# A change to a kernel

A Trainium2 kernel in raw Bass. Each change is traced through the code before it is run; then its result is given, and at the end why.

## The inputs

From the reference program:

~~~python
D_MODEL = 1024
BATCH = 1
SEQ = 512
DEPTH = 1
DEC_BATCH = 8
DEC_SEQ = 1
PAST_LEN = 1024
PAGE_SIZE = 128
POOL_WIDTH = 256
POOL_WINDOWS = (2, 4, 8, 16)
POOL_GROUPS = len(POOL_WINDOWS)
POOL_GROUP_DIM = POOL_WIDTH // POOL_GROUPS
POOL_BUF = max(POOL_WINDOWS) - 1
ATTN_HEADS = 6
HEAD_DIM = 64
ATTN_WIDTH = ATTN_HEADS * HEAD_DIM
DILATED = ((128, 1), (512, 4), (2048, 16))
ATTN_REACH = max(w for w, _ in DILATED)
ATTN_BLOCK = 128
CONV_WIDTH = D_MODEL - POOL_WIDTH - ATTN_WIDTH
CONV_KERNEL = 31
CONV_BUF = CONV_KERNEL - 1
MIX_WIDTH = POOL_WIDTH + ATTN_WIDTH + CONV_WIDTH
IN_PROJ_WIDTH = POOL_WIDTH + 3 * ATTN_WIDTH + 2 * CONV_WIDTH
N_EXPERTS = 32
TOP_K = 4
D_EXPERT = D_MODEL
SWIGLU_ALPHA = 1.702
SWIGLU_LIMIT = 7.0
MOE_BLOCK = 128
DEEPNORM_ALPHA = (2 * DEPTH) ** 0.25
DEEPNORM_BETA = (8 * DEPTH) ** -0.25
LN_EPS = 1e-5
kernel_name = "hymba_pool_dilated_conformer_moe_step"
~~~

The reference program's inputs, by name, type and shape:

~~~text
x_prompt: float32 [1, 512, 1024]
x_sample: float32 [8, 1, 1024]
state_pool: float32 [1, 8, 15, 256]
state_conv: float32 [1, 8, 30, 384]
cache_attn_k: float32 [1, 8, 1024, 6, 64]
cache_attn_v: float32 [1, 8, 1024, 6, 64]
w_in: float32 [1, 1024, 2176]
pool_w: float32 [1, 4, 64, 64]
pool_scale: float32 [1, 256]
conv_w: float32 [1, 31, 384]
conv_b: float32 [1, 384]
conv_ln_g: float32 [1, 384]
conv_ln_b: float32 [1, 384]
w_o: float32 [1, 1024, 1024]
ln1_g: float32 [1, 1024]
ln1_b: float32 [1, 1024]
router_w: float32 [1, 1024, 32]
router_b: float32 [1, 32]
expert_w_in: float32 [1, 32, 1024, 2048]
expert_b_in: float32 [1, 32, 2048]
expert_w_out: float32 [1, 32, 1024, 1024]
expert_b_out: float32 [1, 32, 1024]
ln2_g: float32 [1, 1024]
ln2_b: float32 [1, 1024]
~~~

## The kernel

This version passes the check below. Parts that the changes do not touch are left out, as marked.

~~~python
import math
from contextlib import ExitStack
import numpy as np
import concourse.bass as bass
from concourse import mybir
F32 = mybir.dt.float32
BF16 = mybir.dt.bfloat16
F16 = mybir.dt.float16
I32 = mybir.dt.int32
U32 = mybir.dt.uint32
ALU = mybir.AluOpType
ACT = mybir.ActivationFunctionType
AX = mybir.AxisListType
P = 128
D = 1024
KT = D // P
SEQ = 512
NS = 8
R = SEQ + NS
HALF = R // 2
NT = SEQ // P
POOLW, ATTW, CONVW = 256, 384, 384
NH, HD = 6, 64
# ... lines 24 to 28 left out
PAST = 1024
DILATED = ((128, 1), (512, 4), (2048, 16))
NE, TOPK = 32, 4
FF = 1024
FT = FF // P
# ... lines 34 to 37 left out
CAP = 2 * P
NOVER = 8
NJ = NE + NOVER
PAD0 = R
NROW = R + CAP
FEW = P // 2
TWICE = 3 * CAP
# ... lines 45 to 66 left out
def constants():
# ... lines 68 to 83 left out
    b, h = np.divmod(np.arange(NS * NH), NH)
    put("spread", (b[None, :] == np.arange(NS)[:, None]))
    put("headof", (h[:, None] == np.arange(NH)))
# ... lines 87 to 89 left out
    hb = np.arange(NH * NS)
    put("diag", (h[:, None] == hb // NS) & (b[:, None] == hb % NS))
    put("pad", -(PAD0 + p[:, None] + P * np.arange(2)))
    put("part", np.tile(p[:, None], (1, NT + 1)))
    put("tile0", np.tile(P * np.arange(NT + 1), (P, 1)))
    put("exp", np.tile(np.arange(NE), (P, 1)))
    put("jobno", np.tile(np.arange(NOVER), (P, 1)))
    return c
def slot_ranks():
    few = np.concatenate([np.arange(FEW), np.arange(FEW), np.full(CAP - 2 * FEW, 4 * CAP)])
    return np.tile(np.append(np.arange(TWICE), few).astype(np.float16), (P, 1))
def prompt_bias():
    delta = np.arange(P)[:, None] + (NT - 1) * P - np.arange(SEQ)[None, :]
# ... lines 103 to 109 stand in the diff
STEP = {name: i for i, name in enumerate(STEPS)}
class Chain:
    def __init__(self, eng, sem, base=0):
        self.eng, self.sem, self.base, self.n = eng, sem, base, 0
    def mark(self, ins):
        self.n += 1
        ins.then_inc(self.sem, 1)
        return self.n
    def wait(self, n=None):
        self.eng.wait_ge(self.sem, self.base + (self.n if n is None else n))
    def do(self, ins):
        self.mark(ins)
        self.wait()
def layer(nc, xT, x_prompt, x_sample, pool_prefix, conv_prefix, state_pool, state_conv, cache_k, cache_v,
# ... lines 124 to 126 left out
    x1_dram = nc.dram_tensor("x1_rows", [R, D], F32).ap()
    acc_dram = nc.dram_tensor("acc_rows", [NROW, D], F32).ap()
    with ExitStack() as outer:
        def keep(name, shape, dt=F32):
            return outer.enter_context(nc.sbuf_tensor(name, shape, dt))
        def sem(name):
            return outer.enter_context(nc.semaphore(name))
        ring = keep("ring", [P, 6, 4096])
        cst = keep("cst", [P, NCONST])
        slot_rank = keep("slot_rank", [P, TWICE + CAP], F16)
        rankm = keep("rankm", [P, NT + 1, NE])
# ... lines 138 to 143 stand in the diff
            return cst[0:rows, lo:hi]
        chunk_in = [sem(f"chunk_in{c}") for c in range(6)]
        def load_chunk(eng, e, c):
            if c < 4:
                for g in range(2):
                    eng.dma_start(ring[:, c].rearrange("p (k a n) -> p k a n", k=KT, a=2)[:, :, g],
                                  e_in[bass.ds(e, 1), :, g * FF + 256 * c:g * FF + 256 * (c + 1)]
                                  .rearrange("o (k p) n -> p (o k) n", p=P)).then_inc(chunk_in[c], 16)
            else:
                eng.dma_start(ring[:, c].rearrange("p (k n) -> p k n", k=FT),
                              e_out[bass.ds(e, 1), :, 512 * (c - 4):512 * (c - 3)]
                              .rearrange("o (k p) n -> p (o k) n", p=P)).then_inc(chunk_in[c], 16)
        first_block(nc, locals())
        moe_block(nc, locals())
# ... lines 158 to 165 stand in the diff
    ATTN_IN = POOLW + 3 * ATTW
    def wcols(lo, hi):
        if lo >= ATTN_IN:
            return win[:, 0:KT * 2 * CONVW].rearrange("p (k n) -> p k n", k=KT)[:, :, lo - ATTN_IN:hi - ATTN_IN]
        return win[:, KT * 2 * CONVW:].rearrange("p (k n) -> p k n", k=KT)[:, :, lo:hi]
    pb = flat[:, 0:NH * SEQ].rearrange("p (h q) -> p h q", h=NH)
    sc0 = NH * SEQ
# ... lines 173 to 178 left out
    wo = flat[:, wo0:wo0 + KT * D].rearrange("p (k n) -> p k n", k=KT)
    kc0 = 6 * 4096 - NS * 2 * ATTW
    assert wo0 + KT * D <= kc0 and KT * PROJ <= kc0
    kc = flat[:, kc0:].rearrange("p (b t f) -> p b t f", b=NS, t=2)
    vc = kc
    with ExitStack() as ctx:
        def sb(name, shape, dt=F32):
            return ctx.enter_context(nc.sbuf_tensor(name, shape, dt))
        def bsem(name):
            return ctx.enter_context(nc.semaphore(name))
        xt = sb("xt", [P, KT, R])
        late = xt[:, :, :].rearrange("p k r -> p (k r)")
# ... lines 191 to 200 left out
        conv = sb("conv", [P, 3 * R + 3 * (CBUF + R) + 3 * R])
# ... lines 202 to 205 left out
        x1 = conv[:, 0:2 * D].rearrange("p (u n) -> p u n", u=2)
        bout = conv[0:NE, 2 * D:3 * D]
        accs = conv[:, 3 * D:4 * D]
        xtok = sb("xtok", [P, 2, D])
# ... lines 210 to 213 left out
        ppre = sb("ppre", [P, 2, NS, PBUF])
        cpre = sb("cpre", [P, 3, NS, CBUF])
        rw = sb("rw", [P, KT, NE])
# ... lines 217 to 224 stand in the diff
        dnew = sb("dnew", [NS, NH, NS])
        sn = sb("sn", [NS, NH])
        pool8 = sb("pool8", [P, 2, NS])
        conv8 = sb("conv8", [P, 3, NS])
        nsteps = NH * NT
# ... lines 230 to 234 left out
        topi = sb("topi", [P, 8], U32)
        tf = sb("tf", [P, 16])
        oh4 = sb("oh4", [P, TOPK, NE])
# ... lines 238 to 246 stand in the diff
            return chan[:, lo:hi]
        taps = chn("taps").rearrange("p (i k) -> p i k", i=3)
        pair = [ctx.enter_context(nc.psum_tensor(f"pair{i}", [P, 2, 512], F32)) for i in range(2)]
        bS = [ctx.enter_context(nc.psum_tensor(f"bS{i}", [P, 512], F32)) for i in range(2)]
# ... lines 251 to 253 left out
        ld = {k: bsem(f"ld_{k}") for k in
              "xt gate0 a0 gate1 a1 gate2 a2 k q v pool cst ranks chan pw ppre cpre rw rb kc vc pb wo l1 xr0 xr1 bout bin"
              .split()}
# ... lines 257 to 259 left out
        zero_made = bsem("zero_made")
# ... lines 261 to 285 left out
        pv_even = bsem("pv_even")
        x_scaled = bsem("x_scaled")
        x1_ready = bsem("x1_ready")
# ... lines 289 to 294 stand in the diff
        top_neg = bsem("top_neg")
        top_exp = bsem("top_exp")
        g_ready = bsem("gates_ready")
        gT_done = bsem("gT_done")
        gT_ready = bsem("gT_ready")
# ... lines 300 to 310 left out
        def rows(i):
            return P if i < NT else NS
# ... lines 313 to 316 left out
        def _(sp):
# ... lines 318 to 333 left out
            for lo, hi, t, step in ((0, P, 0, 1), (0, 96, 1, 4), (96, P, 1, 16)):
                first = {1: PAST - P, 4: 512, 16: 0}[step]
# ... lines 336 to 342 left out
            sp.dma_start(o["p_pool"][0, 0], st[0:keep_p, 0:POOLW]).then_inc(stored, 16)
            sp.dma_start(o["s_pool"][0, :, keep_p - 1], st[keep_p:keep_p + NS, 0:POOLW]).then_inc(stored, 16)
            sp.dma_start(o["p_conv"][0, 0], st[0:keep_c, POOLW:]).then_inc(stored, 16)
            sp.dma_start(o["s_conv"][0, :, keep_c - 1], st[keep_c:keep_c + NS, POOLW:]).then_inc(stored, 16)
# ... lines 347 to 366 left out
            for lo, hi, t, step in ((0, P, 0, 1), (0, 96, 1, 4), (96, P, 1, 16)):
                first = {1: PAST - P, 4: 512, 16: 0}[step]
# ... lines 369 to 384 left out
        def _(gp):
# ... lines 386 to 389 left out
            nc.gpsimd.memset(gates[:, :, :], 0.0).then_inc(zeroed, 1)
            def load_rows(i):
                src = x_prompt[0, i * P:(i + 1) * P] if i < NT else x_sample[:, 0]
                gp.dma_start(xtok[0:rows(i), i % 2], src).then_inc(ld[f"xr{i % 2}"], 16)
            for n in range(nsteps):
                gp.wait_ge(s_recip, n + 1)
                w = (n % NT + 1) * P
                if n == NS + 2:
                    gp.wait_ge(k_stored[0], 48)
                    gp.wait_ge(k_stored[1], 32)
                    gp.wait_ge(sn_done, 1)
# ... lines 401 to 404 left out
            gp.wait_ge(conv_out, 1)
            nc.gpsimd.memset(zero, 0.0).then_inc(zero_made, 1)
            gp.wait_ge(ld["l1"], 32)
            for i in range(NT + 1):
                m = rows(i)
                gp.wait_ge(x_scaled, i + 1)
# ... lines 411 to 414 left out
        def _(a):
# ... lines 416 to 464 left out
            for n in range(nsteps + 3):
# ... lines 466 to 477 left out
                if n >= 3:
# ... lines 479 to 486 left out
                    nc.scalar.activation(pt[:, h % 2, 0:i + 1, i * P:(i + 1) * P],
                                         bT[m % 2][:, 0:(i + 1) * P].rearrange("p (j q) -> p j q", q=P),
                                         ACT.Copy).then_inc(pt_done, 1)
# ... lines 490 to 495 left out
            nc.scalar.activation(ps48[:, :, :], bank("probs")[:, 0, 0:2 * NH * NS].rearrange("p (t c) -> p t c", t=2),
                                 ACT.Copy).then_inc(act, 1)
            evac("probs", dnew[:, :, :], bank("probs")[0:NS, 1, 0:NH * NS].rearrange("p (h b) -> p h b", h=NH))
            def ln1_root(i):
                a.wait_ge(var_ready, i + 1)
                nc.scalar.activation(mv[0:rows(i), 3:4], mv[0:rows(i), 1:2], ACT.Sqrt).then_inc(rstd_ready, 1)
            ln1_root(0)
            stepped(a, "sy")
            sy = bank("sy")[:, 0, 0:3 * 2 * NS].rearrange("p (g b j) -> p g b j", g=3, j=2)
# ... lines 505 to 510 stand in the diff
                a.dma_start(x1_dram[i * P:i * P + m], x1[0:m, i % 2]).then_inc(x1_sent[i % 2], 16)
                for q in range(2):
                    a.wait_ge(x1T_done, 2 * i + q + 1)
# ... lines 514 to 534 stand in the diff
        def _(pe):
            def begin(name):
                if STEP[name] >= 2:
                    pe.wait_ge(freed(name), STEP[name] // 2)
                return bank(name)
            def project(name, lo, waits):
                b = begin(name)
                for s in waits:
                    pe.wait_ge(*s)
                for h in range(2):
                    for k in range(KT):
                        mm = nc.tensor.matmul(b[:, h, 0:HALF], wcols(lo, lo + P)[:, k],
                                              xt[:, k, h * HALF:(h + 1) * HALF], start=k == 0, stop=k == KT - 1)
                mm.then_inc(pe_step, 1)
            c0 = POOLW + 3 * ATTW
            pe.wait_ge(ld["xt"], 32)
            for i in range(3):
                project(f"gate{i}", c0 + CONVW + i * P, [(ld[f"gate{i}"], 16)])
                project(f"a{i}", c0 + i * P, [(ld[f"a{i}"], 16)])
            for i in range(2):
                project(f"pool{i}", i * P, [(ld["pool"], 16)])
# ... lines 556 to 559 left out
            for f in range(2):
                nc.tensor.transpose(b[0:PBUF + NS, 0, f * P:(f + 1) * P], up[:, f, SEQ:PBUF + R], C("ident"))
            for f in range(3):
                mm = nc.tensor.transpose(b[0:CBUF + NS, 1, f * P:(f + 1) * P], u[:, f, SEQ:CBUF + R], C("ident"))
            mm.then_inc(pe_step, 1)
            for i in range(3):
                project(f"k{i}", POOLW + ATTW + i * P, [(ld["k"], 16)])
            def channel_sums(name, src, s):
                b = begin(name)
                pe.wait_ge(s, 1)
                for h in range(2):
                    for i in range(3):
                        mm = nc.tensor.matmul(b[:, h, 0:HALF], C("mean"), src[:, i, h * HALF:(h + 1) * HALF],
# ... lines 573 to 580 stand in the diff
            def pool_product(i):
                b = begin(f"pw{i}")
                for h in range(2):
# ... lines 584 to 587 left out
            channel_sums("var", sig, squared)
            pool_product(1)
            emptied(pe, "k2")
            emptied(pe, "q2")
            for name, src in (("ks", kT), ("qs", qT)):
                b = begin(name)
                for f in range(3):
                    mm = nc.tensor.transpose(b[0:NS, 0, f * P:(f + 1) * P], src[:, f, SEQ:R], C("ident"))
                mm.then_inc(pe_step, 1)
            pe.wait_ge(ld["v"], 16)
            def project_v(i):
                b = begin(f"v{i}")
                for k in range(KT):
                    mm = nc.tensor.matmul(b[0:rows(i), 0, 0:ATTW], xt[:, k, i * P:i * P + rows(i)],
                                          wcols(POOLW + 2 * ATTW, POOLW + 3 * ATTW)[:, k],
# ... lines 603 to 715 left out
            def expert_bias(i):
                m = rows(i)
                pe.wait_ge(g_ready, i + 1)
                if i >= 1:
                    pe.wait_ge(gT_ready, i)
                nc.tensor.transpose(bS[1][0:NE, 0:m], gates[0:m, i], C("ident", m)[:, 0:m]).then_inc(gT_done, 1)
                b = begin(f"bo{i}")
                pe.wait_ge(gT_ready, i + 1)
                for h in range(2):
                    mm = nc.tensor.matmul(b[0:m, h], gT[:, 0:m], bout[:, h * 512:(h + 1) * 512], start=True, stop=True)
                mm.then_inc(pe_step, 1)
            emptied(pe, "pw1")
# ... lines 728 to 736 left out
            for i in range(NT + 1):
                router(i)
                if i + 2 == NT:
# ... lines 740 to 746 stand in the diff
                    nc.tensor.matmul(bS[0][:, i * NE:(i + 1) * NE], C("tri" if j == i else "ones", rows(j)),
                                     memb[0:rows(j), j], start=j == 0, stop=j == i)
            for j in range(NT + 1):
# ... lines 750 to 755 stand in the diff
            ch = Chain(d, dve)
            d.wait_ge(zeroed, 4)
            def glu(i):
# ... lines 759 to 762 left out
            def conv_taps(i, lo, hi):
                for t in range(lo, hi):
                    ch.wait()
                    if t == 0:
                        ch.mark(V.tensor_scalar(cy[:, i, 0:SEQ], u[:, i, 0:SEQ], taps[:, i, 0:1], chn("cb")[:, i:i + 1],
                                                ALU.mult, ALU.add))
                    else:
                        ch.mark(V.scalar_tensor_tensor(cy[:, i, 0:SEQ], u[:, i, t:t + SEQ], taps[:, i, t:t + 1],
# ... lines 771 to 791 left out
            ch.wait()
# ... lines 793 to 796 left out
            ch.wait()
            for i in range(3):
                ins = V.tensor_scalar(cy[:, i, SEQ:R], conv8[:, i], chn("cb")[:, i:i + 1], None, ALU.add)
                (ch.mark(ins) if i < 2 else ins.then_inc(conv_done, 1))
# ... lines 801 to 820 left out
            ch.wait()
            for i in range(2):
                ch.mark(V.tensor_tensor(pre[:, i], ppre[:, i], wm[:, i].unsqueeze(1).broadcast_to([P, NS, PBUF]), ALU.mult))
            ch.wait()
            ch.do(V.tensor_reduce(pool8[:, :, :], pre, AX.X, ALU.add))
            ch.do(V.tensor_tensor(pool8[:, :, :], pool8[:, :, :], up[:, :, PBUF + SEQ:], ALU.add))
            for i in range(2):
                ins = V.scalar_tensor_tensor(scr2[:, i, SEQ:R], pool8[:, i], C("invw")[:, i:i + 1],
                                             up[:, i, PBUF + SEQ:], ALU.mult, ALU.subtract)
                (ch.mark(ins) if i == 0 else ins.then_inc(pool_d, 1))
            stepped(d, "mean")
            d.wait_ge(conv_done, 1)
            for i in range(3):
                ins = V.tensor_tensor(halves(cy[:, i]), halves(cy[:, i]), bank("mean")[:, :, 0:HALF], ALU.subtract)
                (ch.mark(ins) if i < 2 else ins.then_inc(freed("mean"), 1))
            emptied(d, "mean")
            ch.wait()
            d.engine_nop().then_inc(centered, 1)
            def sample_scores(s):
# ... lines 840 to 842 left out
                ins = V.tensor_tensor(prod, kc[:, s], bank(f"qb{s}")[:, 0, 0:ATTW].unsqueeze(1).broadcast_to([P, 2, ATTW]),
                                      ALU.mult)
                ins.then_inc(freed(f"qb{s}"), 1)
# ... lines 846 to 849 left out
            V.tensor_scalar(halves(rst), bank("var")[:, :, 0:HALF], EPS, None, ALU.add).then_inc(freed("var"), 1)
# ... lines 851 to 859 left out
            ch.wait()
            for i in range(3):
                ins = V.tensor_tensor(mix[:, 5 + i], cy[:, i], sig[:, i], ALU.mult)
                (ch.mark(ins) if i < 2 else ins.then_inc(conv_out, 1))
            d.wait_ge(conv_out, 1)
            def new_key_scores():
# ... lines 866 to 870 left out
                V.tensor_reduce(sn[:, :], p8.rearrange("p (h e) -> p h e", e=HD), AX.X, ALU.add).then_inc(sn_done, 1)
            def sample_max():
# ... lines 873 to 878 left out
                ch.wait()
# ... lines 880 to 883 left out
            def sample_normed():
                d.wait_ge(s_exp, 1)
                ch.do(V.reciprocal(col48[:, 5:6], col48[:, 4:5]))
                V.tensor_scalar(s48[:, :], s48[:, :], col48[:, 5:6], None, ALU.mult).then_inc(s_prob, 1)
                d.wait_ge(s_prob, 1)
                V.tensor_scalar(dg48[:, :], C("diag", NH * NS), s48[:, 2 * P:], None, ALU.mult).then_inc(s_prob, 1)
            d.wait_ge(ld["pb"], 16)
            for n in range(nsteps + 1):
                if n < NS:
                    ins = sample_scores(n)
                    ins.then_inc(scored, 1) if n == NS - 1 else ch.mark(ins)
# ... lines 895 to 912 left out
            def ln1(i):
# ... lines 914 to 926 left out
                ch.wait()
# ... lines 928 to 935 left out
            def route(i):
# ... lines 937 to 943 left out
                ch.do(V.tensor_tensor(oh4[0:m], C("exp", m).unsqueeze(1).broadcast_to([m, TOPK, NE]),
                                      tf[0:m, 0:4].unsqueeze(2).broadcast_to([m, TOPK, NE]), ALU.is_equal))
                V.tensor_reduce(memb[0:m, i], oh4[0:m].rearrange("p k e -> p e k"), AX.X, ALU.add
# ... lines 947 to 950 left out
                ch.do(V.tensor_tensor(og4[0:m], oh4[0:m], tf[0:m, 12:16].unsqueeze(2).broadcast_to([m, TOPK, NE]),
                                      ALU.mult))
                V.tensor_reduce(gates[0:m, i], og4[0:m].rearrange("p k e -> p e k"), AX.X, ALU.add
                                ).then_inc(g_ready, 1)
            def acc_start(i):
                m = rows(i)
                stepped(d, f"bo{i}")
                if i >= 1:
                    d.wait_ge(acc_sent, 16 * i)
                d.wait_ge(x1_ready, i + 1)
                V.scalar_tensor_tensor(accs[0:m], x1[0:m, i % 2], ALPHA_N,
                                       bank(f"bo{i}")[0:m].rearrange("p h n -> p (h n)"), ALU.mult, ALU.add
                                       ).then_inc(freed(f"bo{i}"), 1)
                emptied(d, f"bo{i}")
                d.engine_nop().then_inc(acc_ready, 1)
            ln1(0)
# ... lines 967 to 1024 stand in the diff
            return ctx.enter_context(nc.sbuf_tensor(name, shape, dt))
        def bsem(name):
            return ctx.enter_context(nc.semaphore(name))
        xg = sb("xg", [P, 2, D])
        xgT = sb("xgT", [P, KT, CAP])
        hid = sb("hid", [P, FT, CAP])
        y = sb("y", [P, 2, D])
        gg = sb("gg", [P, 2, CAP])
        uu = sb("uu", [P, 2, CAP])
        ss = sb("ss", [P, 2, CAP])
        onehot = sb("onehot", [P, NT + 1, CAP], BF16)
        pay = sb("pay", [P, NT + 1, 6], BF16)
        gparts = sb("gparts", [P, NT + 1, NE, 3], BF16)
        grest = sb("grest", [P, NT + 1, NE])
        pads = sb("pads", [P, 2])
# ... lines 1040 to 1044 left out
        idx_cur = sb("idx_cur", [P, 2], I32)
        gate_cur = sb("gate_cur", [P, 2])
        jbias = sb("jbias", [P, 2 * FT])
# ... lines 1048 to 1053 stand in the diff
        px = [ctx.enter_context(nc.psum_tensor(f"px{i}", [P, 512], F32)) for i in range(2)]
        py = [[ctx.enter_context(nc.psum_tensor(f"py{h}{c}", [P, 512], F32)) for c in range(2)] for h in range(2)]
        up_done = bsem("up_done")
        pu_free = bsem("pu_free")
# ... lines 1058 to 1066 left out
        xgT_ready = bsem("xgT_ready")
        down_done = bsem("down_done")
        y_read = [bsem(f"y_read{c}") for c in range(2)]
# ... lines 1070 to 1076 stand in the diff
        scaled2 = bsem("scaled2")
        var2 = bsem("ln2_var_ready")
        rstd2 = bsem("ln2_rstd_ready")
# ... lines 1080 to 1082 left out
        def rows(i):
            return P if i < NT else NS
        def limit(eng):
            return eng.value_load(njobs[0:1, 0:1], min_val=NE, max_val=NJ)
        def job_rows(eng, j):
            return eng.value_load(jobs[0:1, 2, bass.ds(j, 1)], min_val=0, max_val=CAP)
        block = ctx.enter_context(nc.Block())
        @block.sync
        def _(sp):
            sp.dma_start(l2g[:, :], o["ln2_g"].partition_broadcast(P)).then_inc(ln2_in, 16)
            sp.dma_start(l2b[:, :], o["ln2_b"].partition_broadcast(P)).then_inc(ln2_in, 16)
            def load_job(j, e):
                for c in range(4):
                    sp.wait_ge(up_done, FT * j - FT + 2 * c + 2)
                    load_chunk(sp, e, c)
                for c in range(2):
                    sp.wait_ge(down_done, 2 * j - 1 + c)
# ... lines 1100 to 1105 stand in the diff
                    e = sp.value_load(jobs[0:1, 0, bass.ds(j, 1)], min_val=0, max_val=NE - 1)
                    load_job(j, e)
                with sp.Else():
# ... lines 1109 to 1112 left out
        def _(gp):
            nc.gpsimd.memset(xg[:, :, :], 0.0).then_inc(xg_zero, 1)
            def gather(j):
                gp.wait_ge(slots_ready, j + 1)
                gp.sem_inc(gathers, 1)
# ... lines 1118 to 1122 left out
            def scatter(h, n):
                nc.gpsimd.indirect_dma_start(
                    out=acc_dram, out_offset=bass.IndirectOffsetOnAxis(ap=idx_cur[0:n, h:h + 1], axis=0),
                    in_=y[0:n, h], in_offset=None, compute_op=ALU.add).then_inc(scattered[h], 16)
# ... lines 1127 to 1132 stand in the diff
                    n = job_rows(gp, j)
                    gp.wait_ge(turned, j + 1)
                    gather(j + 1)
                    gp.wait_ge(ready, 1)
                    gp.wait_ge(y_read[0], j + 2)
                    gp.wait_ge(y_read[1], j + 2)
                    with gp.If(n > P):
                        scatter(1, P)
                    with gp.Else():
                        scatter(1, 2)
                    with gp.If(n > 96):
                        scatter(0, P)
                    with gp.Else():
                        with gp.If(n > FEW):
                            scatter(0, 96)
                        with gp.Else():
                            scatter(0, 64)
                    gp.wait_ge(scattered[0], 16 * j + 16)
                    gp.wait_ge(scattered[1], 16 * j + 16)
                    gp.sem_inc(y_free, 1)
                with gp.Else():
                    gp.nop()
            gp.wait_ge(gathered[0], 16 * last + 16)
            gp.wait_ge(gathered[1], 16 * last + 16)
            gp.sem_inc(gathers, 1)
            for i in range(NT + 1):
                m = rows(i)
                gp.dma_start(fin[0:m, i], acc_dram[i * P:i * P + m]).then_inc(acc_in[i], 16)
            for i in range(NT + 1):
                m = rows(i)
                gp.wait_ge(scaled2, i + 1)
                nc.gpsimd.tensor_tensor(fin[0:m, i], fin[0:m, i], l2b[0:m], ALU.add).then_inc(y_ready, 1)
        @block.tensor
        def _(pe):
# ... lines 1167 to 1173 left out
            def turn(j, n, before=None):
                pe.wait_ge(gathered[0], 16 * j + 16)
                pe.wait_ge(gathered[1], 16 * j + 16)
                with pe.If(n > P):
                    if before is not None:
                        pe.wait_ge(y_read[0], before + 1)
                        pe.wait_ge(y_read[1], before + 1)
# ... lines 1181 to 1189 left out
            def up(j, n):
                for f in range(FT):
                    c, q = divmod(f, 2)
                    if q == 0:
                        pe.wait_ge(chunk_in[c], 32 * j + 32)
                    w = ring[:, c].rearrange("p (k a n) -> p k a n", k=KT, a=2)
                    pe.wait_ge(pu_free, FT * j + f + 1)
# ... lines 1197 to 1201 left out
            def down(j, n):
                for c in range(2):
                    pe.wait_ge(chunk_in[4 + c], 16 * j + 16)
                    pe.wait_ge(y_read[c], j + 1)
# ... lines 1206 to 1208 left out
                    for h in range((n + P - 1) // P):
                        m = min(P, n - h * P)
                        for k in range(FT):
                            if c == 0 and h == 0:
                                pe.wait_ge(hid_done, FT * j + k + 1)
                            mm = nc.tensor.matmul(py[h][c][0:m, :], hid[:, k, h * P:h * P + m], w[:, k],
                                                  start=k == 0, stop=k == FT - 1)
                    mm.then_inc(down_done, 1)
            def down_few(j):
                for c in range(2):
                    pe.wait_ge(chunk_in[4 + c], 16 * j + 16)
                    pe.wait_ge(y_read[c], j + 1)
                for k in range(FT):
                    pe.wait_ge(hid_done, FT * j + k + 1)
                    for c in range(2):
                        mm = nc.tensor.matmul(py[0][c][c * FEW:(c + 1) * FEW, :], hid[:, k, 0:FEW],
                                              ring[:, 4 + c, 512 * k:512 * (k + 1)], start=k == 0, stop=k == FT - 1)
                        if k == FT - 1:
                            mm.then_inc(down_done, 1)
            def by_rows(n, f, j):
# ... lines 1229 to 1232 left out
                        f(j, 160)
                with pe.Else():
                    with pe.If(n > 96):
# ... lines 1236 to 1244 stand in the diff
                    n = job_rows(pe, j)
                    following = job_rows(pe, j + 1)
                    pe.wait_ge(xgT_ready, j + 1)
# ... lines 1248 to 1250 left out
                    with pe.If(n > FEW):
# ... lines 1252 to 1257 left out
        def _(a):
            def copy_turned(j, n):
                with a.If(n > P):
                    a.wait_ge(turned, j + 1)
                    for q in range(2):
                        nc.scalar.activation(xgT[:, 4 * q:4 * q + 4, P:2 * P],
                                             py[1][q][:, :].rearrange("p (k s) -> p k s", k=4), ACT.Copy)
# ... lines 1265 to 1267 left out
                for q in range(2):
                    ins = nc.scalar.activation(xgT[:, 4 * q:4 * q + 4, 0:P],
# ... lines 1270 to 1275 stand in the diff
                    n = job_rows(a, j)
                    following = job_rows(a, j + 1)
                    def sigmoids(width):
                        for f in range(FT):
                            a.wait_ge(g_ready, FT * j + f + 1)
                            nc.scalar.activation(ss[:, f % 2, 0:width], gg[:, f % 2, 0:width], ACT.Sigmoid,
                                                 scale=SW_ALPHA).then_inc(sig_done, 1)
                    with a.If(n > P):
                        sigmoids(CAP)
# ... lines 1285 to 1290 left out
                    with a.If(n > P):
                        results_ready()
                        nc.scalar.activation(y[:, 1, 0:512], py[1][0][:, :], ACT.Copy, scale=gate_cur[:, 1:2])
# ... lines 1294 to 1296 left out
                    nc.scalar.activation(y[:, 0, 0:512], py[0][0][:, :], ACT.Copy, scale=gate_cur[:, 0:1]
                                         ).then_inc(y_read[0], 1)
                with a.Else():
                    a.nop()
            def ln2_root(i):
                a.wait_ge(var2, i + 1)
                nc.scalar.activation(mv2[0:rows(i), i, 3:4], mv2[0:rows(i), i, 1:2], ACT.Sqrt).then_inc(rstd2, 1)
            ln2_root(0)
            for i in range(NT + 1):
                m = rows(i)
# ... lines 1307 to 1310 left out
                a.dma_start(dst, fin[0:m, i]).then_inc(y_out, 16)
        @block.vector
# ... lines 1313 to 1337 stand in the diff
                V.tensor_copy(pay[:, :, 3:6], gparts[:, :, bass.ds(e, 1)].rearrange("p i o c -> p i (o c)")
                              ).then_inc(dve, 1)
                V.tensor_tensor(onehot[:, :, :], rankm[:, :, bass.ds(e, 1)].broadcast_to([P, NT + 1, CAP]),
                                slot_rank[:, bass.ds(first, CAP)].unsqueeze(1).broadcast_to([P, NT + 1, CAP]),
                                ALU.is_equal).then_inc(onehot_ready, 1)
            def name_slots(j):
                d.wait_ge(slots_done, j + 1)
                got = px[0][:, 0:12].rearrange("p (h c) -> p h c", c=6)
                V.tensor_reduce(gate_next[:, :], got[:, :, 3:6], AX.X, ALU.add).then_inc(dve, 1)
                V.tensor_reduce(numbers[:, :], got[:, :, 1:3], AX.X, ALU.add).then_inc(dve, 1)
# ... lines 1348 to 1364 stand in the diff
            with d.Fori(0, NJ) as j:
                with d.If(j < last):
                    n = job_rows(d, j)
                    e = d.value_load(jobs[0:1, 0, bass.ds(j, 1)], min_val=0, max_val=NE - 1)
                    def hidden(width):
                        at = Chain(d, dve, before + per_job * j)
                        at.do(V.tensor_copy(jbias[:, :], binT[:, bass.ds(e, 1), :].rearrange("p o f -> p (o f)")))
                        def finish(f):
                            d.wait_ge(sig_done, FT * j + f + 1)
                            V.tensor_tensor(hid[:, f, 0:width], uu[:, f % 2, 0:width], ss[:, f % 2, 0:width], ALU.mult
                                            ).then_inc(hid_done, 1)
                        for f in range(FT):
                            d.wait_ge(up_done, FT * j + f + 1)
                            V.tensor_scalar(gg[:, f % 2, 0:width], pu[f % 2][:, 0, 0:width], jbias[:, f:f + 1], SW_LIMIT,
                                            ALU.add, ALU.min).then_inc(g_ready, 1)
                            V.tensor_scalar(uu[:, f % 2, 0:width], pu[f % 2][:, 1, 0:width],
                                            jbias[:, FT + f:FT + f + 1], SW_LIMIT + 1.0, ALU.add, ALU.min
                                            ).then_inc(pu_free, 1)
                            if f > 0:
                                finish(f - 1)
                            d.wait_ge(pu_free, FT * j + f + 3)
                            d.wait_ge(g_ready, FT * j + f + 1)
                            at.do(V.scalar_tensor_tensor(uu[:, f % 2, 0:width], uu[:, f % 2, 0:width], 1.0 - SW_LIMIT,
                                                         gg[:, f % 2, 0:width], ALU.max, ALU.mult))
                            if f == 0:
# ... lines 1390 to 1394 left out
                                at.wait()
# ... lines 1396 to 1418 left out
                    with d.If(n > FEW):
                        results_ready()
                        V.tensor_scalar(y[:, 0, 512:], py[0][1][:, :], gate_cur[:, 0:1], None, ALU.mult
                                        ).then_inc(y_read[1], 1)
                    with d.Else():
                        results_ready()
                        V.tensor_scalar(y[0:FEW, 0, 512:], py[0][1][FEW:P, :], gate_cur[FEW:P, 0:1], None, ALU.mult
                                        ).then_inc(y_read[1], 1)
                with d.Else():
                    d.nop()
            fc = Chain(d, sem("ln2_chain"))
            d.wait_ge(ln2_in, 32)
            for i in range(NT + 1):
# ... lines 1432 to 1436 left out
                fc.wait()
# ... lines 1438 to 1486 left out
~~~

## The check

Each version is built for the chip and then run in the instruction-level simulator with its race detector on. The run must end, and the outputs must be finite and agree with the reference within bounds. A version can fail by a data race, a semaphore race, a deadlock, NaN or inf, wrong values, a read of memory that it has not written, or a refusal by the build. The simulator fills memory that was never written with NaN and refuses most reads of bytes that still belong to an earlier tile.

## Change 1, to the kernel above

~~~diff
--- before.py
+++ after.py
@@ -103,7 +103,7 @@
     b = log_count(delta)[:, None, :] - slopes()[None, :, None] * delta[:, None, :]
     return np.maximum(b, MASKED * 2).astype(np.float32)
 STEPS = (["gate0", "a0", "gate1", "a1", "gate2", "a2", "pool0", "pool1", "states", "k0", "k1", "k2",
-          "q0", "mean", "q1", "q2", "pw0", "var", "pw1", "ks", "qs", "v0", "kt0", "v1", "kt1", "v2", "kt2", "v3", "kt3", "v4"]
+          "q0", "q1", "mean", "q2", "pw0", "var", "pw1", "ks", "qs", "v0", "kt0", "v1", "kt1", "v2", "kt2", "v3", "kt3", "v4"]
          + [f"qb{b}" for b in range(NS)] + ["pv0", "scored", "pv1", "pv2", "probs", "wo0", "wo1", "sy",
             "wo2", "bo0", "wo3", "bo1", "wo4", "bo2", "bo3", "bo4"])
 SCORED_AT, SOFTMAX_AT = NS + 4, NS + 4
@@ -138,6 +138,7 @@
         gates = keep("gates", [P, NT + 1, NE])
         jobs = keep("jobs", [1, 3, NJ + 2], I32)
         njobs = keep("njobs", [1, 1], I32)
+        counts = keep("counts", [1, NE])
         binT = keep("binT", [P, NE, 2 * FT])
         def C(name, rows=P):
             lo, hi = CONST[name]
@@ -158,8 +159,8 @@
 def first_block(nc, o):
     xT, x_prompt, x_sample, w_in, w_o, cache_k, cache_v, state_pool, state_conv = (
         o[k] for k in "xT x_prompt x_sample w_in w_o cache_k cache_v state_pool state_conv".split())
-    ring, rankm, gates, jobs, njobs, binT, C, sem, load_chunk = (
-        o[k] for k in "ring rankm gates jobs njobs binT C sem load_chunk".split())
+    ring, rankm, gates, jobs, counts, binT, C, load_chunk = (
+        o[k] for k in "ring rankm gates jobs counts binT C load_chunk".split())
     x1_dram, acc_dram = o["x1_dram"], o["acc_dram"]
     flat = ring[:, :, :].rearrange("p c n -> p (c n)")
     win = flat[:, 0:KT * PROJ]
@@ -217,8 +218,7 @@
         rb = sb("rb", [1, NE])
         st = sb("st", [NS + CBUF, POOLW + CONVW])
         ssc = sb("ssc", [P, 2, NH * NS])
-        s48w = sb("s48", [NH * NS, 5 * NE + 3 * (NJ + 2)])
-        s48 = s48w[:, 0:2 * P + 1]
+        s48 = sb("s48", [NH * NS, 2 * P + 1])
         col48 = sb("col48", [NH * NS, 8])
         ps48 = sb("ps48", [P, 2, NH * NS])
         dg48 = sb("dg48", [NH * NS, NH * NS])
@@ -238,9 +238,6 @@
         og4 = sb("og4", [P, TOPK, NE])
         memb = sb("memb", [P, NT + 1, NE])
         gT = sb("gT", [NE, P])
-        jr = s48[0:1, 0:5 * NE].rearrange("p (k e) -> p k e", e=NE)
-        jv = late[0:1, 2 * D:2 * D + 3 * NOVER * NE].rearrange("p (k v e) -> p k v e", k=3, e=NE)
-        jf = s48w[0:1, 5 * NE:5 * NE + 3 * (NJ + 2)].rearrange("p (k j) -> p k j", k=3)
         zero = cpre[:, 0:2].rearrange("p i b t -> p (i b t)")[:, 0:D // 4]
         def chn(name):
             lo, hi = CHAN[name]
@@ -289,6 +286,7 @@
         x1_sent = [bsem(f"x1_sent{i}") for i in range(2)]
         acc_ready = bsem("acc_ready")
         acc_sent = bsem("acc_sent")
+        pads_zeroed = bsem("pads_zeroed")
         x1T_done = bsem("x1T_done")
         x1T_ready = bsem("x1T_ready")
         lg_done = bsem("lg_done")
@@ -505,6 +503,17 @@
             nc.scalar.activation(mix[0:HD, 2:5, SEQ:R], sy[0:HD, :, :, 0], ACT.Copy).then_inc(act, 1)
             nc.scalar.activation(mix[HD:P, 2:5, SEQ:R], sy[HD:P, :, :, 1], ACT.Copy).then_inc(freed("sy"), 1)
             ln1_root(1)
+            a.wait_ge(zero_made, 1)
+            for q in range(CAP // P):
+                for c in range(4):
+                    a.dma_start(acc_dram[PAD0 + q * P:PAD0 + (q + 1) * P, c * (D // 4):(c + 1) * (D // 4)], zero
+                                ).then_inc(pads_zeroed, 16)
+            def acc_store(i):
+                a.wait_ge(acc_ready, i + 1)
+                a.dma_start(acc_dram[i * P:i * P + rows(i)], accs[0:rows(i)]).then_inc(acc_sent, 16)
+            def gates_turned(i):
+                a.wait_ge(gT_done, i + 1)
+                nc.scalar.activation(gT[:, 0:rows(i)], bS[1][0:NE, 0:rows(i)], ACT.Copy).then_inc(gT_ready, 1)
             for i in range(NT + 1):
                 m = rows(i)
                 a.wait_ge(x1_ready, i + 1)
@@ -514,21 +523,19 @@
                     nc.scalar.activation(x1t[:, i % 2, 4 * q:4 * q + 4, 0:m],
                                          bT[q][:, 0:4 * m].rearrange("p (k r) -> p k r", k=4), ACT.Copy
                                          ).then_inc(x1T_ready, 1)
+                if 1 <= i < NT:
+                    ln1_root(i + 1)
                 a.wait_ge(top_neg, i + 1)
                 nc.scalar.activation(tf[0:m, 4:8], top[0:m, 0:4], ACT.Exp, bias=tf[0:m, 8:9],
                                      accum_out=tf[0:m, 9:10]).then_inc(top_exp, 1)
-                a.wait_ge(gT_done, i + 1)
-                nc.scalar.activation(gT[:, 0:m], bS[1][0:NE, 0:m], ACT.Copy).then_inc(gT_ready, 1)
-                if i < 3:
-                    ln1_root(i + 2)
-                a.wait_ge(acc_ready, i + 1)
-                a.dma_start(acc_dram[i * P:i * P + m], accs[0:m]).then_inc(acc_sent, 16)
-            a.wait_ge(zero_made, 1)
-            for q in range(CAP // P):
-                for c in range(4):
-                    a.dma_start(acc_dram[PAD0 + q * P:PAD0 + (q + 1) * P, c * (D // 4):(c + 1) * (D // 4)], zero
-                                ).then_inc(acc_sent, 16)
-            a.wait_ge(acc_sent, 16 * (NT + 1 + 4 * (CAP // P)))
+                if i < NT - 1:
+                    gates_turned(i)
+                    acc_store(i)
+            for i in (NT - 1, NT):
+                gates_turned(i)
+                acc_store(i)
+            a.wait_ge(acc_sent, 16 * (NT + 1))
+            a.wait_ge(pads_zeroed, 64 * (CAP // P))
             a.wait_ge(x1_sent[0], 48)
             a.wait_ge(x1_sent[1], 32)
         @block.tensor
@@ -573,8 +580,8 @@
                                               start=i == 0, stop=i == 2)
                 mm.then_inc(pe_step, 1)
             project("q0", POOLW, [(ld["q"], 16)])
+            project("q1", POOLW + P, [])
             channel_sums("mean", cy, conv_done)
-            project("q1", POOLW + P, [])
             project("q2", POOLW + 2 * P, [])
             pe.wait_ge(pool_d, 1)
             pe.wait_ge(ld["pw"], 16)
@@ -740,7 +747,8 @@
                     emptied(pe, "sy")
                 if i + 2 <= NT:
                     out_proj(i + 2)
-                expert_bias(i)
+                if i < NT - 1:
+                    expert_bias(i)
             pe.wait_ge(m_ready, NT + 1)
             for i in range(NT + 1):
                 for j in range(i + 1):
@@ -750,6 +758,8 @@
                 mm = nc.tensor.matmul(bS[0][:, (NT + 1) * NE:(NT + 2) * NE], C("ones", rows(j)), memb[0:rows(j), j],
                                       start=j == 0, stop=j == NT)
             mm.then_inc(rank_done, 1)
+            for i in (NT - 1, NT):
+                expert_bias(i)
         @block.vector
         def _(d):
             V = nc.vector
@@ -967,58 +977,23 @@
             ln1(1)
             for i in range(NT + 1):
                 route(i)
-                if i < 3:
+                if i < NT - 1:
                     acc_start(i)
                     ln1(i + 2)
-                elif i == 3:
-                    acc_start(i)
             d.wait_ge(rank_done, 1)
             ch.do(V.tensor_scalar(rankm[:, :, :], memb[:, :, :], -1.0, 1e6, ALU.add, ALU.mult))
             ch.mark(V.tensor_tensor(rankm[:, :, :], rankm[:, :, :],
                                     bS[0][:, 0:(NT + 1) * NE].rearrange("p (i e) -> p i e", e=NE), ALU.add))
-            ch.do(V.memset(jf, 0.0))
-            row = lambda k: jr[:, k, :]
-            CNT, OV, BASE, TMP, TMP2 = range(5)
-            ch.do(V.tensor_copy(row(CNT), bS[0][0:1, (NT + 1) * NE:(NT + 2) * NE]))
-            ch.mark(V.tensor_scalar(row(OV), row(CNT), float(CAP), None, ALU.is_gt))
-            ch.do(V.tensor_scalar(row(TMP), row(CNT), float(2 * CAP), None, ALU.is_gt))
-            ch.do(V.tensor_tensor(row(OV), row(OV), row(TMP), ALU.add))
-            ch.do(V.tensor_copy(row(TMP), row(OV)))
-            a, b, w = TMP, TMP2, 1
-            while w < NE:
-                ch.mark(V.tensor_copy(jr[:, b, 0:w], jr[:, a, 0:w]))
-                ch.do(V.tensor_tensor(jr[:, b, w:], jr[:, a, w:], jr[:, a, 0:NE - w], ALU.add))
-                a, b, w = b, a, 2 * w
-            ch.mark(V.tensor_scalar(jf[:, 0, NJ:NJ + 1], jr[:, a, NE - 1:], float(NE), None, ALU.add))
-            ch.do(V.tensor_tensor(row(BASE), row(a), row(OV), ALU.subtract))
-            ch.mark(V.tensor_copy(njobs[:, :], jf[:, 0, NJ:NJ + 1]))
-            ch.mark(V.tensor_copy(jf[:, 0, 0:NE], C("exp", 1)))
-            ch.mark(V.tensor_scalar(jf[:, 2, 0:NE], row(CNT), float(CAP), None, ALU.min))
-            over = lambda k: jv[:, k]
-            both = lambda ap: ap.unsqueeze(1).broadcast_to([1, NOVER, NE])
-            ch.do(V.tensor_tensor(over(0), C("jobno", 1).unsqueeze(2).broadcast_to([1, NOVER, NE]), both(row(BASE)),
-                                  ALU.subtract))
-            ch.do(V.tensor_tensor(over(1), over(0), both(row(OV)), ALU.is_lt))
-            ch.do(V.tensor_scalar(over(2), over(0), 0.0, None, ALU.is_ge))
-            ch.do(V.tensor_tensor(over(1), over(1), over(2), ALU.mult))
-            ch.do(V.tensor_tensor(over(2), over(1), both(C("exp", 1)), ALU.mult))
-            ch.do(V.tensor_reduce(jf[:, 0, NE:NJ], over(2), AX.X, ALU.add))
-            ch.do(V.tensor_scalar(over(0), over(0), 1.0, float(CAP), ALU.add, ALU.mult))
-            ch.do(V.tensor_tensor(over(0), over(0), over(1), ALU.mult))
-            ch.do(V.tensor_reduce(jf[:, 1, NE:NJ], over(0), AX.X, ALU.add))
-            ch.do(V.tensor_tensor(over(2), over(1), both(row(CNT)), ALU.mult))
-            ch.do(V.tensor_reduce(jf[:, 2, NE:NJ], over(2), AX.X, ALU.add))
-            ch.do(V.tensor_tensor(jf[:, 2, NE:NJ], jf[:, 2, NE:NJ], jf[:, 1, NE:NJ], ALU.subtract))
-            ch.do(V.tensor_scalar(jf[:, 2, NE:NJ], jf[:, 2, NE:NJ], float(CAP), None, ALU.min))
-            ch.mark(V.tensor_scalar(jf[:, 1, 0:NE], row(CNT), float(FEW), float(TWICE), ALU.is_le, ALU.mult))
-            ch.do(V.tensor_scalar(jf[:, 2, NE:NJ], jf[:, 2, NE:NJ], FEW + 1.0, None, ALU.max))
-            ch.do(V.memset(jf[:, 0, NJ:], 0.0))
-            ch.mark(V.tensor_copy(jobs[:, :, :], jf))
+            ch.do(V.tensor_copy(counts[:, :], bS[0][0:1, (NT + 1) * NE:(NT + 2) * NE]))
+            ch.mark(V.tensor_copy(jobs[:, 0, 0:NE], C("exp", 1)))
+            ch.mark(V.tensor_scalar(jobs[:, 1, 0:NE], counts[:, :], float(FEW), float(TWICE), ALU.is_le, ALU.mult))
+            ch.mark(V.tensor_scalar(jobs[:, 2, 0:NE], counts[:, :], float(CAP), None, ALU.min))
+            acc_start(NT - 1)
             acc_start(NT)
             ch.wait()
 def moe_block(nc, o):
-    ring, slot_rank, rankm, gates, jobs, njobs, binT, C, sem, load_chunk, chunk_in = (
-        o[k] for k in "ring slot_rank rankm gates jobs njobs binT C sem load_chunk chunk_in".split())
+    ring, slot_rank, rankm, gates, jobs, njobs, counts, binT, C, sem, load_chunk, chunk_in = (
+        o[k] for k in "ring slot_rank rankm gates jobs njobs counts binT C sem load_chunk chunk_in".split())
     x1_dram, acc_dram = o["x1_dram"], o["acc_dram"]
     with ExitStack() as ctx:
         def sb(name, shape, dt=F32):
@@ -1048,6 +1023,9 @@
         l2g = sb("l2g", [P, D])
         l2b = sb("l2b", [P, D])
         fin = sb("fin", [P, NT + 1, D])
+        jr = sb("table_rows", [1, 4, NE])
+        jv = sb("table_pairs", [1, 3, NOVER, NE])
+        jf = sb("table", [1, 3, NOVER + 2])
         bn2 = sb("bn2", [P, 2, 6])
         mv2 = sb("mv2", [P, NT + 1, 4])
         pu = [ctx.enter_context(nc.psum_tensor(f"pu{i}", [P, 2, CAP], F32)) for i in range(2)]
@@ -1070,7 +1048,8 @@
         scattered = [bsem(f"scattered{h}") for h in range(2)]
         gathers = bsem("gathers")
         y_free = bsem("y_free")
-        ready = bsem("constants_ready")
+        ready = bsem("results_zeroed")
+        table_ready = bsem("table_ready")
         xg_zero = bsem("xg_zero")
         ln2_in = bsem("ln2_in")
         acc_in = [bsem(f"acc_in{i}") for i in range(NT + 1)]
@@ -1100,6 +1079,7 @@
                     load_chunk(sp, e, 4 + c)
             with sp.Fori(1, NE) as j:
                 load_job(j, j)
+            sp.wait_ge(table_ready, 1)
             last = limit(sp)
             with sp.Fori(NE, NJ) as j:
                 with sp.If(j < last):
@@ -1127,6 +1107,7 @@
             gp.wait_ge(xg_zero, 1)
             gather(0)
             gp.engine_nop().then_inc(y_free, 1)
+            gp.wait_ge(table_ready, 1)
             last = limit(gp)
             with gp.Fori(0, NJ) as j:
                 with gp.If(j < last):
@@ -1236,9 +1217,9 @@
                         f(j, 128)
                     with pe.Else():
                         f(j, 96)
-            pe.wait_ge(ready, 1)
             slots(0)
             turn(0, job_rows(pe, 0))
+            pe.wait_ge(table_ready, 1)
             last = limit(pe)
             with pe.Fori(0, NJ) as j:
                 with pe.If(j < last):
@@ -1270,6 +1251,7 @@
                                                px[q][:, :].rearrange("p (k s) -> p k s", k=4), ACT.Copy)
                 ins.then_inc(xgT_ready, 1)
             copy_turned(0, job_rows(a, 0))
+            a.wait_ge(table_ready, 1)
             last = limit(a)
             with a.Fori(0, NJ) as j:
                 with a.If(j < last):
@@ -1313,25 +1295,6 @@
         def _(d):
             V = nc.vector
             ch = Chain(d, dve)
-            for b in pu:
-                V.memset(b[:, :, :], 0.0).then_inc(pu_free, 1)
-            for h in range(2):
-                for c in range(2):
-                    ins = V.memset(py[h][c][:, :], 0.0)
-                    if h == 1:
-                        ins.then_inc(y_read[c], 1)
-            ch.mark(V.memset(y[:, :, :], 0.0))
-            ch.mark(V.tensor_scalar(binT[:, :, FT:], binT[:, :, FT:], 1.0, None, ALU.add))
-            ch.mark(V.memset(pay[:, :, 0:1], 1.0))
-            ch.mark(V.tensor_copy(pay[:, :, 1], C("part")))
-            ch.mark(V.tensor_copy(pay[:, :, 2], C("tile0")))
-            ch.mark(V.tensor_copy(gparts[:, :, :, 0], gates[:, :, :]))
-            ch.wait()
-            ch.do(V.tensor_tensor(grest[:, :, :], gates[:, :, :], gparts[:, :, :, 0], ALU.subtract))
-            ch.do(V.tensor_copy(gparts[:, :, :, 1], grest[:, :, :]))
-            ch.do(V.tensor_tensor(grest[:, :, :], grest[:, :, :], gparts[:, :, :, 1], ALU.subtract))
-            ch.mark(V.tensor_copy(gparts[:, :, :, 2], grest[:, :, :]))
-            ch.mark(V.tensor_copy(pads[:, :], C("pad")))
             def find_slots(j):
                 e = d.value_load(jobs[0:1, 0, bass.ds(j, 1)], min_val=0, max_val=NE - 1)
                 first = d.value_load(jobs[0:1, 1, bass.ds(j, 1)], min_val=0, max_val=TWICE)
@@ -1348,17 +1311,66 @@
                 V.scalar_tensor_tensor(pads[:, :], got[:, :, 0], -1.0, C("pad"), ALU.add, ALU.mult).then_inc(dve, 1)
             def number_slots(j):
                 V.tensor_tensor(idx_next[:, :], pads[:, :], numbers[:, :], ALU.add).then_inc(slots_ready, 1)
-            ch.wait()
+            def job_table():
+                OV, BASE, TMP, TMP2 = range(4)
+                row = lambda k: jr[:, k, :]
+                ch.mark(V.memset(jf[:, :, :], 0.0))
+                ch.mark(V.tensor_scalar(row(OV), counts[:, :], float(CAP), None, ALU.is_gt))
+                ch.do(V.tensor_scalar(row(TMP), counts[:, :], float(2 * CAP), None, ALU.is_gt))
+                ch.do(V.tensor_tensor(row(OV), row(OV), row(TMP), ALU.add))
+                ch.do(V.tensor_copy(row(TMP), row(OV)))
+                a, b, w = TMP, TMP2, 1
+                while w < NE:
+                    ch.mark(V.tensor_copy(jr[:, b, 0:w], jr[:, a, 0:w]))
+                    ch.do(V.tensor_tensor(jr[:, b, w:], jr[:, a, w:], jr[:, a, 0:NE - w], ALU.add))
+                    a, b, w = b, a, 2 * w
+                ch.mark(V.tensor_scalar(njobs[:, :], jr[:, a, NE - 1:], float(NE), None, ALU.add))
+                ch.do(V.tensor_tensor(row(BASE), row(a), row(OV), ALU.subtract))
+                over = lambda k: jv[:, k]
+                both = lambda ap: ap.unsqueeze(1).broadcast_to([1, NOVER, NE])
+                expert, first, number = (jf[:, k, 0:NOVER] for k in range(3))
+                ch.do(V.tensor_tensor(over(0), C("jobno", 1).unsqueeze(2).broadcast_to([1, NOVER, NE]), both(row(BASE)),
+                                      ALU.subtract))
+                ch.mark(V.tensor_tensor(over(1), over(0), both(row(OV)), ALU.is_lt))
+                ch.do(V.tensor_scalar(over(2), over(0), 0.0, None, ALU.is_ge))
+                ch.do(V.tensor_tensor(over(1), over(1), over(2), ALU.mult))
+                ch.do(V.tensor_tensor(over(2), over(1), both(C("exp", 1)), ALU.mult))
+                ch.do(V.tensor_reduce(expert, over(2), AX.X, ALU.add))
+                ch.do(V.tensor_scalar(over(0), over(0), 1.0, float(CAP), ALU.add, ALU.mult))
+                ch.do(V.tensor_tensor(over(0), over(0), over(1), ALU.mult))
+                ch.mark(V.tensor_reduce(first, over(0), AX.X, ALU.add))
+                ch.do(V.tensor_tensor(over(2), over(1), both(counts[:, :]), ALU.mult))
+                ch.do(V.tensor_reduce(number, over(2), AX.X, ALU.add))
+                ch.do(V.tensor_tensor(number, number, first, ALU.subtract))
+                ch.do(V.tensor_scalar(number, number, float(CAP), FEW + 1.0, ALU.min, ALU.max))
+                V.tensor_copy(jobs[:, :, NE:], jf[:, :, :]).then_inc(table_ready, 1)
+            ch.mark(V.memset(pay[:, :, 0:1], 1.0))
+            ch.mark(V.tensor_copy(pay[:, :, 1], C("part")))
+            ch.mark(V.tensor_copy(pay[:, :, 2], C("tile0")))
+            ch.do(V.tensor_copy(gparts[:, :, :, 0], gates[:, :, :]))
+            ch.do(V.tensor_tensor(grest[:, :, :], gates[:, :, :], gparts[:, :, :, 0], ALU.subtract))
+            ch.do(V.tensor_copy(gparts[:, :, :, 1], grest[:, :, :]))
+            ch.do(V.tensor_tensor(grest[:, :, :], grest[:, :, :], gparts[:, :, :, 1], ALU.subtract))
+            ch.do(V.tensor_copy(gparts[:, :, :, 2], grest[:, :, :]))
             find_slots(0)
             ch.n += 1
+            ch.mark(V.tensor_scalar(binT[:, :, FT:], binT[:, :, FT:], 1.0, None, ALU.add))
             ch.wait()
-            d.engine_nop().then_inc(ready, 1)
             name_slots(0)
             ch.n += 3
             ch.wait()
             number_slots(0)
             find_slots(1)
             ch.n += 1
+            job_table()
+            for b in pu:
+                V.memset(b[:, :, :], 0.0).then_inc(pu_free, 1)
+            for h in range(2):
+                for c in range(2):
+                    ins = V.memset(py[h][c][:, :], 0.0)
+                    if h == 1:
+                        ins.then_inc(y_read[c], 1)
+            V.memset(y[:, :, :], 0.0).then_inc(ready, 1)
             before = ch.n
             per_job = FT + 8
             last = limit(d)
~~~

### Trace

1. The diff, in order.
   - STEPS: "mean" moves from after q0 to after q1. bank() and freed() depend on this order.
   - `counts` [1, NE] F32 is kept in the outer scope. first_block drops `njobs` and `sem` and takes `counts`.
   - s48w shrinks to s48 [48, 257]. jr, jv, jf leave first_block.
   - New semaphore `pads_zeroed`.
   - ACT, first block: pad stores move before the row loop; ln1_root, gates_turned and acc_store are reordered.
   - PE: q1 precedes channel_sums("mean"); expert_bias(3) and (4) follow the rank matmuls.
   - DVE: acc_start(3) and (4) follow rankm; counts and jobs[.., 0:NE] are written; the overflow table goes.
   - moe_block: jr, jv, jf become tensors; semaphores `ready` and `table_ready`; waits on sp, gp, pe, a; PE loses its `ready` wait at the top; DVE setup is reordered.

2. STEPS parity. Indices: q0=12, q1=13, mean=14, q2=15, pw0=16. The bank pair appears to alternate by parity, since `begin` waits `freed(name) >= STEP//2`. PE issues q0, q1, mean, q2, which matches the list. Do consumers agree? DVE takes mean with `stepped(d, "mean")` and increments `freed("mean")`. Before, mean was odd and q1 even; now q1 is odd and mean even. On each parity the freed increments must come in order: even q0, mean, pw0; odd k2?, q1, q2. With k0=9, k1=10, k2=11, odd holds k2, q1, q2, var(17) and even holds q0, mean, pw0, pw1(18).
   `emptied(d, "mean")` waits for the freed count of its parity. If ACT evacuates the q banks, ACT handles q1 without needing mean. The ACT evacuation order is left out, but evacuations of q0, q1, q2 in sequence fit either list. PE q2 begins at freed odd >= 7, which q1 gives. pw0 begins at freed even >= 8, which mean gives. DVE mean waits on conv_done and pe_step only. No cycle is visible.

3. DVE "mean" increment: `ch.mark(ins) if i < 2 else ins.then_inc(freed("mean"), 1)`, then `emptied(d,"mean")`. If freed("q0") came from another engine on the same parity semaphore, could mean's increment race it? PE begins mean only at freed(even) >= 7, so q0 had been emptied. Ordered.

4. Pad stores. `a.wait_ge(zero_made, 1)` now stands before the row loop. gpsimd makes zero after `gp.wait_ge(conv_out, 1)`, and after the nsteps loop, whose last wait is s_recip 24. ACT has finished its n loop and sy by then. zero is in cpre, read by DVE for the conv sample part before conv_out. gp then waits `ld["l1"]`, which does not depend on ACT's later work as printed. The memset itself precedes that. No wait on ACT's row loop, so no cycle.
   Does an acc_dram range overlap? PAD0=520 to 776 for pads against rows 0 to 519: disjoint. Total pads_zeroed: 2*4*16=128, and the wait is 64*2=128. acc_sent ends at 16*5=80. Both agree. DVE's `acc_sent, 16*i` is now fed only by row stores, and pads carry their own semaphore, so no mixed increments.

5. ACT row loop by hand. ln1_root(0) before sy, ln1_root(1) after. In the loop, i=1 does root(2), i=2 root(3), i=3 root(4). DVE: ln1(0), ln1(1), then route(0), acc_start(0), ln1(2), route(1), acc_start(1), ln1(3), route(2), acc_start(2), ln1(4), route(3), route(4), then rank.
   ACT i=0: x1_ready 1, store, x1T, top_neg 1, exp, gates_turned(0), acc_store(0). i=1: x1_ready 2, store, x1T for 1, root(2) waits var_ready 3. DVE ln1(2) follows acc_start(0). acc_start(0) waits `stepped bo0` from PE expert_bias(0), which needs gT_ready 1, given at ACT i=0. Good. Then x1T for 1 on PE needs x1_ready 2: done before. ln1(2) may need x1_sent[0], given.
   i=1 continues: top_neg 2 from route(1), which follows ln1(2), whose rstd is supplied by root(2) just before. Good. gates_turned(1), acc_store(1) after acc_start(1). i=2: x1_ready 3 (ln1(2)), root(3), after ln1(3) var, after acc_start(1). Good. top_neg 3 by route(2) after ln1(3). gates(2), acc_store(2). i=3: x1_ready 4, root(4), top_neg 4, exp. No gates turned. i=4: x1_ready 5, x1T, top_neg 5, exp. Then gates(3), acc_store(3), gates(4), acc_store(4).

6. PE row loop. Router(i) for i=3 and 4 run without a bias between. Router(4) needs x1T_ready and x1t slot 0; slot reuse follows router 2. lg in a PSUM bank: router(3) and (4) share a bank with waits inside the left-out lines. STEPS order: wo4 "bo2","bo3","bo4": expert_bias(0) bo0 after wo2, bo1 after wo3, bo2 after wo4. Unchanged. bo3 then bo4: begin(bo3) needs earlier frees.
   Does router's bS[0] or bS[1] use collide? The rank matmuls write bS[0][:, 0:192]; expert_bias transposes into bS[1]. DVE reads bS[0] rankm while PE writes bS[1]: different banks. If router logits live in bS[1] or bS[0], DVE has read them by route(4), before g_ready 5; the rank matmuls wait m_ready 5. m_ready comes after the logits are read. For bS[1]: expert_bias(3) waits g_ready 4, already past; route(4) may still be reading logits. m_ready 5 is issued after the top-k, so logits are consumed. ok.

7. tf and oh4 single buffers: previously ACT exp(i+1) could not precede route(i)'s end, as top_neg is in DVE order. gates for i=3 and i=4 are distinct slices. route(4) top_neg comes after route(3). Fine.
   gT: gates_turned(3) writes gT; PE bias(2) must have read it. gT_done 4 is PE's transpose of 3, issued after bias(2)'s matmuls, and PE matmuls complete in program order. gT_ready waits hold.

8. x1 slots. acc_start(3) reads `x1[0:m, 1]`, acc_start(4) slot 0. ln1(4) writes x1 slot 0 after acc_start(2) read slot 0: order is acc_start(2), then ln1(4), kept. ln1(3) wrote slot 1 after acc_start(1). No later write. x1T, x1_sent fine. accs: acc_start(3) waits acc_sent 48, given by acc_store(2) at ACT i=2. acc_start(4) waits 64: ACT acc_store(3) waits acc_ready 4, fine.
   PE bias(3) is after rank matmuls, which wait m_ready 5, which needs router(4), which needs out_proj(4): issued at i=2. wo4's bank needs wo3's free, from ln1(3), which follows acc_start(1) on DVE. No cycle. bo3 bank parity: bo3 follows bo2 with wait; freed. Fine.

9. DVE tail. `ch.do(V.tensor_copy(counts...))` waits all marks, including rankm. jobs[:,0,0:NE] from C("exp",1), I32 from F32. jobs row 2: min(count, CAP). Marks are closed by the final ch.wait(). The rankm ops on bS[0] complete. `emptied(d, bo3)` holds. acc_start(4) is followed by `ch.wait()`.
   jobs has NJ+2 = 42 columns; NE: = 10 columns, and jf is [1,3,10]: shapes agree. first_block no longer writes 32:42; job_table does in block two.

10. Who reads jobs[.., 32] early? In the fori loop `job_rows(pe, j+1)` with j=31 reads column 32, after the table_ready wait. ACT likewise. sp's loop 1..31 uses load_job(j,j); the first expert 0 load is elsewhere. DVE find_slots(1) reads column 1. Gp reads jobs in its loop only after the wait. DVE's `limit(d)` reads njobs with DVE ops marking njobs: `ch.mark` of njobs, then many ch.do; the last write to jobs, by `V.tensor_copy(...).then_inc(table_ready, 1)`, has no DVE wait afterwards in the shown lines.

11. Does DVE itself wait for table_ready? After job_table come memsets, `before = ch.n`, `last = limit(d)`, then Fori with `job_rows(d, j)` reading `jobs[0:1, 2, j]`, and presumably find_slots(j+2) reading jobs[.., j+2] in the left-out lines. The value_load is by the DVE sequencer; no wait on table_ready stands in the DVE stream. Is there a closing line? njobs: the mark is followed by `ch.do(... BASE)`, so it is completed before limit(d). jobs[:, :, NE:]: read by DVE at j=32 (or 30 via find_slots). In between the loop performs `at.do` waits and waits on other engines' semaphores: sig_done from ACT, which runs its loop only after `a.wait_ge(table_ready, 1)`. up_done from PE also after its table_ready wait. So DVE's `up_done >= 1` at j=0 implies PE passed table_ready: transitively ordered. j=0 reads columns 0 and, in find_slots, about 2: disjoint from 32:42, though a detector treating dynamic `bass.ds(j,1)` by real address sees only the concrete column. Does `n = job_rows(d, 0)` clash? Column 0, written in block one. Closed.

12. Chain counts. find_slots(0): two dve increments? printed: pay copy incs dve, onehot incs onehot_ready; `ch.n += 1`. Between pay[:, :, 3:6] write and binT mark: order on one queue. `ch.wait()` before name_slots(0) covers. In the old code find_slots waited for pay and gparts by ch.wait(); now the last `ch.do` waits all, including pay marks. name_slots: 3 incs; matches n += 3. number_slots: slots_ready. find_slots(1) writes pay 3:6 and onehot: PE slots(0) must have read them; name_slots waited slots_done 1. Fine. After find_slots(1) ch.n +=1, job_table's ch.do uses waits to the right count, dve base 0. `before = ch.n` is taken after job_table; memsets carry other semaphores. per_job unchanged. Dve base: loop waits at before. Fine.

13. `pads`: name_slots writes it with C("pad") directly, and formerly `pads` was initialised; it is wholly overwritten. numbers reduce of got 1:3 fine. px[0] first written by slots(0), with start; PE no longer waits `ready`, but slots(0) presumably waits onehot_ready; the pay and gparts values are complete before onehot issue, and pay copy 3:6 has dve inc while onehot_ready is one op later. Is the pay copy complete when onehot_ready fires? DVE completes in queue order (strict FIFO), and in the loop the same pair is used. But a detector: pay[:,:,0:3] were waited. Same form as for each j.

14. PE turn(0): writes px and, if n > P, py[1][q]. The old `pe.wait_ge(ready, 1)` ordered this after DVE's memset of py[1]. Now DVE memsets py[h][c] after job_table, with no wait on PE or ACT. For j=0 with count > 128, `before is None`, so PE transposes xg into py[1][q] and ACT copies out, guarded by gathered only, while DVE zeros py[1] after the table. Is n > P for expert 0? 520 rows*4/32 averages 65; over 128 depends on the router draw. If n <= 128, turn uses px only. So with the usual draw the access is not made.
    pu memset: PE up waits pu_free 1, fine. py[0] down waits y_read 1, given at h=1 memset, after h=0 memset in order. The y memset: `ready`; gp waits ready before scatter; but ACT writes y only after down_done. ACT y[:,0,0:512] after y_read: DVE memset of y is issued after y_read increments, with `ready` its sole signal. Does ACT wait on `ready`?

15. y ordering. ACT's `activation(y[:, 0, 0:512], ...)` is preceded by results_ready(), body left out; it presumably waits down_done. Chain: PE down(0) waits hid_done, from DVE `finish`, issued after the y memset on DVE. hid_done's increment follows the memset in DVE's order, plus DVE's at.do waits count dve increments issued after it. In-order completion (ScalarE, VectorE strict FIFO) makes the memset land first. DVE's own y write on the same queue is likewise later. Formerly the y memset was marked and waited. DVE's own write-after-write on `y` is ordered by its at.do waits on increments issued after the memset; gp waits ready. Closed on FIFO and these waits.

16. PSUM collisions for job 0: PE memory px, turn(0) and memsets of pu/py in different banks; pu are 2 banks ([P,2,256] F32 = 2 KiB each), px 2, py 4: eight banks. SBUF: jr 512 B, jv 3072 B, jf 120 B in moe_block, about 3.7 KiB. counts 128 B outer. moe total: ring 96 KiB, fin 20, xgT 8, hid 8, xg 8, y 8, l2g/l2b 8, binT 2 KiB (P*32*16*4), slot_rank 2 KiB, onehot 2.5 KiB; gg/uu/ss 6; the rest small: near 175 KiB plus unseen, under 208. Fits; the unseen part is small.

17. binT: the +1 mark is before ch.wait, and hidden reads after. binT's load is in block one. `sem` dropped from first_block: bsem is used there; the printed body has no sem( use. `late` still used by others. njobs written as F32 to I32 by tensor_scalar: conversion on output, exact 32..40. The table's number row for columns 40, 41: NOVER:NOVER+2 stays 0 from the memset, mark then ch.do waits it. over(1) mark then over(2) writes elsewhere; next ch.do waits both. `first` mark followed by ch.do. jr row TMP2 vs loops same. Unused overflow jobs number clamps to FEW+1 = 65 as before.
    gp `y_free`, scatter: fine. Old table padded column 40's n to 0; same now.

18. Weighing. The riskiest new access is DVE's late memset of py[1] against turn(0), live only if expert 0 holds over 128 rows; next is the y memset, closed by FIFO and hid_done. For job-table reads, the `table_ready` waits close every engine, and DVE by up_done. The deadlock walk closed. Forecast: it passes, with residual risk in the py[1] memset.

Verdict before the run: it passes the check (chance of passing: 70 in 100).

### Result

The version passed the check.

## Why change 1 passed

A near version failed with a data race:

~~~text
RaceCondition: Single-core race (core 0)
WRITE(conv) without proper synchronization with prior op READ(conv) that updates acc_sent to 144, but this WRITE only waited on acc_sent >= 128. The prior op is SDMA packets on HWDGE queue of Activation (qActDynamicHW) engines 0,1,2,3,4,5,6,7,8,9,10,11,12,13,14,15 (#19 on engine 0).
Prior Instruction I-435 : ACT DMACopy wait:S[acc_ready]>=1 out=[dt.float32@acc_rows_set:[[1024, 128], [1, 1024]]] in=[dt.float32@conv_set+3072:[[4770, 128], [1, 1024]]] queue=qActDynamicHW mode=Copy oob_is_err=True cce_op=AluOpType.bypass single_packet=False ant_dge_precooked=True  update:S[acc_sent]+=16
[cut]
~~~

From that version to this one (the hunks that bear on the fault; 4 others are left out):

~~~diff
--- before.py
+++ after.py
@@ -287,4 +286,6 @@
         x1_sent = [bsem(f"x1_sent{i}") for i in range(2)]
         acc_ready = bsem("acc_ready")
+        acc_sent = bsem("acc_sent")
+        pads_zeroed = bsem("pads_zeroed")
         x1T_done = bsem("x1T_done")
         x1T_ready = bsem("x1T_ready")
@@ -507,5 +508,5 @@
                 for c in range(4):
                     a.dma_start(acc_dram[PAD0 + q * P:PAD0 + (q + 1) * P, c * (D // 4):(c + 1) * (D // 4)], zero
-                                ).then_inc(acc_sent, 16)
+                                ).then_inc(pads_zeroed, 16)
             def acc_store(i):
                 a.wait_ge(acc_ready, i + 1)
@@ -534,4 +535,6 @@
                 gates_turned(i)
                 acc_store(i)
+            a.wait_ge(acc_sent, 16 * (NT + 1))
+            a.wait_ge(pads_zeroed, 64 * (CAP // P))
             a.wait_ge(x1_sent[0], 48)
             a.wait_ge(x1_sent[1], 32)
~~~

The easiest place to break was `accs`, one buffer that lies inside `conv` and is reused for all five row tiles. Before rewriting it, `acc_start(i)` does `d.wait_ge(acc_sent, 16 * i)`. The change moves the eight pad stores ahead of every row store. Had they still counted on `acc_sent`, they would bring 8 × 16 = 128 by themselves, and the waits for 16, 32, 48 and 64 could each pass before the last row store it stands for had read `accs`.

The near version did that. The message names the `ACT DMACopy` after `acc_ready` >= 1, which takes `acc_sent` from 128 to 144 while it reads `conv`. The later WRITE(conv) is likely `acc_start(1)`. No printed DVE line waits for 128, so that figure is likely the level the checker credits.

Here `.then_inc(pads_zeroed, 16)` gives the pads their own count. `acc_sent` then counts only row stores, and each waits for `acc_ready`, so 16 × i means that i stores are complete. The closing waits, 80 and 128, keep all stores inside the first block. The rule comes from the code and the message, and it agrees with the skill page on DMA, under which only a DMA's full increment shows that its data has landed.

On a chip. No chip run of this version is shown, and a pass in the simulator leaves that open.

The trace in hindsight. The forecast was right. Step 4 decided it: pads and rows have separate semaphores with totals 128 and 80, "so no mixed increments". Step 8 supplied the `accs` waits of 48 and 64.

Step 15 rests the `y` memset on queue FIFO together with waits on DVE increments issued after it; the pass settles that for the checker only. Steps 2, 6, 11 and 15 lean on left-out lines or a presumption. The pass settles the doubts about parity, deadlock and the job table.

Step 14's `py[1]` doubt stays open: with more than 128 rows for expert 0, no printed line orders the late memset against `turn(0)`. Not run as far as shown.

To carry over. When DMAs that count on a shared semaphore are moved ahead of others, recount every intermediate wait on it: a wait for 16 × i protects a reused buffer only if nothing can supply the count before the transfers it stands for are done with that buffer.
